# A change to a kernel

A Trainium2 kernel in raw Bass. Each change is traced through the code before it is run; then its result is given, and at the end why.

## The inputs

From the reference program:

~~~python
D_MODEL = 2048
BATCH = 1
SEQ = 256
DEPTH = 2
GRID_W = 64
CTX_LEN = 256
N_EVEN = (DEPTH + 1) // 2
N_ODD = DEPTH // 2
POOL_WINDOWS = (2, 4, 8, 16)
N_POOL = 4
POOL_W = D_MODEL // 2
POOL_GROUP = POOL_W // N_POOL
RWKV_W = D_MODEL // 2
RWKV_HEAD = 64
RWKV_HEADS = RWKV_W // RWKV_HEAD
LORA_W = 64
GN_EPS = 64e-5
ATT_HEADS = 16
HEAD_DIM = D_MODEL // ATT_HEADS
KV_HEADS = 4
GROUP = ATT_HEADS // KV_HEADS
ATT_W = ATT_HEADS * HEAD_DIM
KV_W = KV_HEADS * HEAD_DIM
AXIS_DIM = HEAD_DIM // 2
ROPE_THETA = 10000.0
Q_BLOCK = 128
EV_GATE_W = POOL_W + RWKV_W
EV_IN = POOL_W + 3 * RWKV_W + 4 * LORA_W + EV_GATE_W
EV_SPLITS = (POOL_W, POOL_W + RWKV_W, POOL_W + 2 * RWKV_W, POOL_W + 3 * RWKV_W,
             POOL_W + 3 * RWKV_W + 2 * LORA_W, POOL_W + 3 * RWKV_W + 4 * LORA_W)
OD_IN = ATT_W + 2 * KV_W + ATT_W
DEEPNORM_ALPHA = (2 * DEPTH) ** 0.25
DEEPNORM_BETA = (8 * DEPTH) ** -0.25
DEPTH_2 = 1
N_MEM = 256
D_MIX = D_MODEL
GROUP_W = D_MIX // 4
GLA_HEADS = 4
def setup_inputs(seed=0):
    out = dict(first_inputs(seed))
    for name, value in second_inputs(seed + 1).items():
        if name != "x":
            out[name + "_2"] = value
    return out
def setup_inputs(seed=0):
    import zlib
    import numpy as np
    out = dict(_drawn_inputs(seed))
    spreads = {}
    factors = {'c_ctx': 2.729,
     'mod_b': 8.0,
     'pool_scale': 8.0,
     'rw_mu_lora': 4.712,
     'rw_w2': 8.0,
     'rw_a0': 8.0,
     'rw_k_k': 8.0,
     'rw_k_a': 7.379,
     'rw_gn_g': 8.0,
     'rw_gn_b': 8.0,
     'q_norm_g': 8.0,
     'k_norm_g': 8.0,
     'gla_gk_b_2': 5.535,
     'gla_norm_g_2': 8.0,
     'hy_ffn_b1_2': 8.0,
     'hy_ffn_b2_2': 7.44,
     'hy_sin_freq_2': 8.0,
     'grp_norm_g_2': 4.238,
     'mem_norm_g_2': 8.0,
     'final_norm_g_2': 2.741}
    for name, (base, spread) in spreads.items():
        noise = np.random.default_rng([zlib.crc32(name.encode()), seed]).standard_normal(out[name].shape)
        drawn = base * np.exp(spread * noise) if base else spread * noise
        out[name] = __import__('jax').numpy.asarray(drawn.astype(out[name].dtype))
    for name, factor in factors.items():
        out[name] = (out[name] * factor).astype(out[name].dtype)
    return out
~~~

## The kernel

This version passes the check below. Parts that the changes do not touch are left out, as marked.

~~~python
from contextlib import ExitStack
import numpy as np
import concourse.bass as bass
from concourse import mybir
F32 = mybir.dt.float32
F32R = mybir.dt.float32r
ALU = mybir.AluOpType
ACT = mybir.ActivationFunctionType
AXX = mybir.AxisListType.X
P = 128
D = 2048
KT = D // P
T = 256
# ... lines 14 to 30 left out
DFF = 5632
FT = DFF // P
# ... lines 33 to 38 left out
    at, cols, off = {}, [], 0
    for name, a in parts:
        a = np.asarray(a, np.float64)
        full = np.zeros((P, a.shape[1]))
        full[: a.shape[0]] = a
        at[name] = (off, a.shape[1])
# ... lines 45 to 73 left out
        lo, hi = np.clip(t - w // 2, 0, T), np.clip(t - w // 2 + w, 0, T)
# ... lines 75 to 112 left out
    feats = np.concatenate([tt[:, None], np.cos(fa), -np.sin(fa)], 1)
# ... lines 114 to 123 left out
VECS = [
# ... lines 125 to 133 left out
for _n, _, _w in VECS:
# ... lines 135 to 141 left out
    cols = [np.asarray(x[key], np.float32).reshape(-1, P).T for _, key, _ in VECS]
# ... lines 143 to 151 left out
MUL, ADD, SUB, POW = ALU.mult, ALU.add, ALU.subtract, ALU.pow
# ... lines 153 to 156 left out
    def __init__(self, items):
        self.items, self.n = items, 0
# ... lines 159 to 162 left out
    def __init__(self, ap, base, end):
        self.ap, self.at, self.end = ap, base, end
    def take(self, n):
        a, self.at = self.at, self.at + n
# ... lines 167 to 169 left out
    def __init__(self):
        self.named, self.counts, self.sems = {}, {}, {}
    def again(self, sems):
        self.counts, self.sems = {}, sems
    def at(self, *name):
        return self.named.get(name) or self.unknown(name)
# ... lines 176 to 179 left out
    def then_inc(self, sem, n):
        return self
class Eng:
    def __init__(self, e, table, sem):
        self.e, self.table, self.sem, self.had, self.tail = e, table, sem, {}, None
    def on(self, sem):
        self.sem = sem
    def n(self, *names, sem=None, by=1):
        s = sem or self.sem
        c = self.table.counts[s] = self.table.counts.get(s, 0) + by
        for name in names:
            self.table.named[name] = (s, c)
        if sem is None:
            self.tail = (s, c)
        return self.table.sems.get(s), by
    def here(self, *name):
        self.table.named[name] = self.tail
    def last(self):
        return self.tail
    def wait_ge(self, sem, count):
        if self.e is not None and self.had.get(sem, 0) < count:
            self.had[sem] = count
            self.e.wait_ge(self.table.sems[sem], count)
    def tt(self, o, a, b, op):
        return Nothing() if self.e is None else self.e.tensor_tensor(o, a, b, op)
    def ts(self, o, a, s1, s2, op0, op1=None):
        if self.e is None:
            return Nothing()
        return self.e.tensor_scalar(o, a, s1, None, op0) if op1 is None else self.e.tensor_scalar(o, a, s1, s2, op0, op1)
    def stt(self, o, a, s, b, op0, op1):
        return Nothing() if self.e is None else self.e.scalar_tensor_tensor(o, a, s, b, op0, op1)
# ... lines 211 to 216 left out
    def add_up(self, o, a):
        return Nothing() if self.e is None else self.e.tensor_reduce(o, a, AXX, ADD)
# ... lines 219 to 226 left out
    def act(self, o, a, f, scale=1.0, bias=0.0, accum=None):
        if self.e is None:
            return Nothing()
        if accum is not None:
            return self.e.activation(o, a, f, bias=bias, scale=scale, accum_out=accum)
        return self.e.activation(o, a, f, bias=bias, scale=scale)
    def mm(self, o, l, r, start, stop):
        return Nothing() if self.e is None else self.e.matmul(o, l, r, start=start, stop=stop)
# ... lines 235 to 238 left out
class Piece:
    def __init__(self, slot, use, base, m, n, after):
        self.slot, self.use, self.base, self.m, self.n, self.after = slot, use, base, m, n, after
        self.name = (slot, use)
class Group:
    def __init__(self, act_, kt, tiles, w, c0, n, kind, args, done, is_feats, order):
        self.act, self.kt, self.tiles, self.w, self.c0, self.n = act_, kt, tiles, w, c0, n
        self.kind, self.args, self.done, self.feats = kind, args, done, is_feats
        self.order = order or list(range(0, kt, 4))
        self.banks = None
    def row(self, k):
        return self.order[k // 4] + k % 4
class Sum:
    def __init__(self, c0, kind, *args):
        self.c0, self.kind, self.args, self.bank = c0, kind, args, None
class Blocks:
    def __init__(self, number, piece, off, last, blocks):
        self.number, self.piece, self.off, self.last, self.blocks = number, piece, off, last, blocks
        self.part = number % 3
class Unit:
    def __init__(self, group, k, m, half, last_half):
        self.group, self.k, self.m, self.half, self.last_half = group, k, m, half, last_half
        self.piece = self.number = self.part = None
# ... lines 262 to 273 left out
class Lane:
    def __init__(self, take):
        t = take
        self.r, self.v, self.kp, self.t1 = (t(256) for _ in range(4))
        self.AR = t(512).rearrange("p (c a t) -> p c a t", c=2, a=2)
        self.B, self.K = t(256), t(256)
        fd = t(512)
        self.BDf, self.KDf = fd[:, 0:256], fd[:, 256:512]
        self.Vt = t(256).rearrange("p (c h n) -> p c h n", c=2, h=2)
        self.S = [t(64), t(64)]
        self.dc = t(16)
        o = t(3584)
        q = lambda a: o[:, a:a + 256]
        self.rs, self.sq, self.k, self.lw, self.bc, self.ag, self.kk, self.bb = (q(256 * i) for i in range(8))
        self.BE = o[:, 2048:2560]
        self.E = o[:, 2560:3328]
        self.E3 = [self.E[:, 256 * i:256 * i + 256] for i in range(3)]
        self.E2D = q(3328)
        hc = lambda ap: ap.rearrange("p (h c a n) -> p h c a n", h=2, c=2, a=2)
        self.LR, self.KR = hc(o[:, 0:512]), hc(o[:, 512:1024])
        self.X = o[:, 1024:1536].rearrange("p (c h n) -> p c h n", c=2, h=2)
        self.Xf = o[:, 1024:1536]
        self.BKD = o[:, 1536:2048]
        self.BD = o[:, 1536:1792].rearrange("p (c h n) -> p c h n", c=2, h=2)
        self.KD = o[:, 1792:2048].rearrange("p (c h n) -> p c h n", c=2, h=2)
# ... lines 299 to 304 stand in the diff
        self.x = x.rearrange("p (k t) -> p k t", k=k)
        self.raw = [self.x[:, i, :] for i in range(k)]
        t = self.x.shape[2]
        four = lambda ap: [R(ap[:, i * t:(i + 4) * t]).rearrange("p (k t) -> p k t", k=4) for i in range(0, k, 4)]
        lo4, hi4 = four(x), four(hi)
        self.lo = [lo4[i // 4][:, i % 4, :] for i in range(k)]
        self.hi = [hi4[i // 4][:, i % 4, :] for i in range(k)]
    def cols(self, k, tl=None):
        c = slice(0, self.x.shape[2]) if tl is None else slice(tl * P, tl * P + P)
        return self.hi[k][:, c], self.lo[k][:, c]
class Tiles(Pair):
    def __init__(self, name, lo, hi, R):
        self.name, self.raw = name, lo
        self.lo, self.hi = [R(a) for a in lo], [R(a) for a in hi]
    def cols(self, k, tl=None):
        c = slice(0, self.raw[k].shape[1]) if tl is None else slice(tl * P, tl * P + P)
        return self.hi[k][:, c], self.lo[k][:, c]
def whole(n):
    return (n + LINE - 1) // LINE * LINE
def layout(nc, ctx, I, out):
    M = Memory()
    M.I, M.out = I, out
# ... lines 327 to 332 left out
    M.bank = [ctx.enter_context(nc.psum_tensor(f"bank{i}", [P, 512], F32))[:] for i in range(2)]
    lanes = [ctx.enter_context(nc.psum_tensor(f"lane{i}", [P, 1536], F32))[:] for i in range(2)]
    M.bank += [a[:, 512 * i:512 * i + 512] for a in lanes for i in range(3)]
    M.pair = [a[:, 0:1024].rearrange("p (b n) -> p b n", b=2) for a in lanes]
    M.cm = sb("cm", cm_np.shape[1])[:, 0:cm_np.shape[1]]
    M.vec = sb("vec", NVEC)[:, 0:NVEC]
    M.vx = sb("vx", 16)[:, 0:16]
    M.smod = sb("smod", KT * 32)[:]
    M.smv = M.smod.rearrange("p (k s) -> p k s", s=32)
    M.mrows = sb("mrows", 512)[:]
    M.modv = sb("modv", 192)[:]
    M.omu = sb("omu", 48)[:, 0:48]
    M.gnb = sb("gnb", 8)[:, 0:8]
    M.small = sb("small", 64)[:]
    M.st2 = sb("st2", 64)[:]
    M.ring = sb("ring", RING * PIECE)[:]
    fixed = [cm_np.shape[1], NVEC, 16, KT * 32, 512, 192, 48, 8, 64, 64, RING * PIECE]
    free_words = (53140 - sum(whole(n) for n in fixed)) // LINE * LINE
    arena_at = nc.sbuf_base
    assert arena_at % (4 * LINE) == 0
    arena = sb("arena", free_words)
    views = {}
    def R(ap):
        key = ap.offset, ap.shape[1]
        if key not in views:
            views[key] = nc.alloc_sbuf_tensor_at(f"r{key[0]}_{key[1]}", [P, key[1]], F32R, offset=arena_at + 4 * key[0])
        return views[key][:]
    at = lambda o, n: arena[:, o:o + n]
    XR = free_words - 3 * PIECE
    XK = 20480
    M3 = XK + 2 * D
    MF, RT, GAP = 8192, 12288, 16384
    M.R, M.at = R, at
# ... lines 366 to 368 left out
    M.C = C
    M.ident, M.nh = C("ident"), C("neghalf")
    M.SI = [M.cm[:, cm_at[f"sc{d}"][0]:cm_at[f"sc{d}"][0] + 128] for d in range(2)]
    M.vcol = lambda name, i: M.vec[:, VEC_AT[name][0] + i:VEC_AT[name][0] + i + 1]
    M.v0 = lambda n, w: M.vec[:, VEC_AT[n][0]:VEC_AT[n][0] + w]
    M.w0h, M.a0h, M.omka, M.ps_h = M.small[:, 0:16], M.small[:, 16:32], M.small[:, 32:40], M.small[:, 48:56]
    M.mv = [M.modv[:, 96 * l:96 * l + 96].rearrange("p (f s) -> p f s", s=2) for l in range(2)]
    M.mb = [M.vec[:, VEC_AT["mod_b"][0] + 48 * l:VEC_AT["mod_b"][0] + 48 * l + 48] for l in range(2)]
# ... lines 377 to 379 left out
    M.modcol = modcol
    sp = Space(arena, 0, free_words)
    M.h0 = Pair("h0", sp.take(KT * SEQ2), sp.take(KT * SEQ2), KT, R)
    M.hT = M.h0.x
    mark_mix = KT * SEQ2 + 8 * SEQ2
    M.mix_r = at(KT * SEQ2, 8 * SEQ2).rearrange("p (k t) -> p k t", k=8)
    M.lora = [sp.take(256).rearrange("p (j n) -> p j n", j=2) for _ in range(2)]
    lraw = sp.take(2 * 516)
    M.tw, M.ta = sp.take(512), sp.take(512)
    seg2 = lambda ap: ap.rearrange("p (s t) -> p s t", s=2)
    M.wd_p, M.ad_p = seg2(lraw[:, 0:516]), seg2(lraw[:, 516:1032])
    M.rkv = [[seg2(sp.take(516)) for _ in range(3)] for _ in range(2)]
    M.sg = [sp.take(512) for _ in range(2)]
    M.o_d = [lraw[:, 0:512], lraw[:, 512:1024]]
    lanes_at = sp.at
    M.lane = [Lane(sp.take), Lane(sp.take)]
# ... lines 396 to 400 left out
    M.stretch = stretch
    M.stage = [sp.take(512) for _ in range(2)]
    M.spill = nc.dram_tensor("spill", [16, P, 512], F32, kind="Internal").ap()
    M.spill_mix = nc.dram_tensor("spill_mix", [8, P, 512], F32, kind="Internal").ap()
    assert sp.at <= XR, (sp.at, XR)
    M.parts = [(R(at(XR + i * PIECE, PIECE // 2)), R(at(XR + i * PIECE + PIECE // 2, PIECE // 2))) for i in range(3)]
    sp.at = mark_mix
    M.mix_p = sp.take(8 * SEQ2).rearrange("p (k t) -> p k t", k=8)
    M.x_tm = sp.take(4 * D).rearrange("p (t n) -> p t n", t=4)
    mark_pool = sp.at
    M.cpool = sp.take(cp_np.shape[1])
    M.cnt = [M.cpool[:, cp_at[f"cnt{g}"][0]:cp_at[f"cnt{g}"][0] + T].unsqueeze(1).to_broadcast([P, 2, T]) for g in range(4)]
    M.poolw = sp.take(2048).rearrange("p (g k n) -> p g k n", g=4, k=2)
    lo_at = [mark_mix + k * SEQ2 if k < 8 else KT * SEQ2 + (k - 8) * SEQ2 for k in range(KT)]
    M.mix = Tiles("mix", [at(lo_at[k], SEQ2) for k in range(KT)], [at(k * SEQ2, SEQ2) for k in range(KT)], R)
    PADW = 272
    M.edges = sp.take(24 * PADW).rearrange("p (s t) -> p s t", s=24)
    M.apad = [M.edges[:, 2 * i:2 * i + 2, :] for i in range(8)]
    M.sums = [[M.edges[:, 16 + 4 * j + 2 * i:18 + 4 * j + 2 * i, :] for i in range(2)] for j in range(2)]
    M.sgp = at(0, 8 * 512).rearrange("p (f t) -> p f t", f=8)
    assert sp.at + 2048 <= XR
    M.pooled = [[seg2(sp.take(512)) for _ in range(2)] for _ in range(2)]
    sp = Space(arena, mark_pool, XR)
    M.lng, M.lnb = sp.take(D), sp.take(D)
    M.dtmp = sp.take(512)
    lnst = sp.take(128)
    sp.at = XK + 2 * D + 3 * 2048
    M.gbc = [sp.take(D) for _ in range(2)]
    M.lnq = [lnst[:, 32 * tl:32 * tl + 32] for tl in range(4)]
    half_of = lambda side: lambda o: at(o + T * (1 - side), T)
    lat, ctx_ = half_of(LAT), half_of(CTX)
    M.h1l = Tiles("h1l", [lat(o) for o in lo_at], [lat(k * SEQ2) for k in range(KT)], R)
    M.h1c = Tiles("h1c", [ctx_(o) for o in lo_at], [ctx_(k * SEQ2) for k in range(KT)], R)
    M.xk = M.x_tm[:, 2:4, :]
    sp = Space(arena, XK + 2 * D, XR)
    M.ksb = sp.take(4 * 512).rearrange("p (t n) -> p t n", t=4)
    M.vsb = sp.take(4 * 512).rearrange("p (t n) -> p t n", t=4)
    M.kT = sp.take(4 * 512).rearrange("p (h t) -> p h t", h=4)
    qsb_ = sp.take(2 * D)
    M.qsb = qsb_.rearrange("p (t n) -> p t n", t=2)
    M.rtmp = [sp.take(512) for _ in range(3)]
    M.crope = sp.take(cr_np.shape[1])
    M.rope = lambda nm, tl, x: M.crope[:, cr_at[nm][0] + tl * 64 + 32 * x:cr_at[nm][0] + tl * 64 + 32 * x + 32] \
        .unsqueeze(1).to_broadcast([P, 4, 32])
    M.qg, M.kg = sp.take(P), sp.take(P)
    M.st1 = sp.take(64)
    M.gtmp = [sp.take(T) for _ in range(2)]
    M.gF = Tiles("gF", [ctx_(o) for o in lo_at], [qsb_[:, k * T:k * T + T] for k in range(KT)], R)
    M.qT = at(0, 2 * 4096).rearrange("p (h s t) -> p h s t", h=16, s=2)[:, :, 0, :]
    M.pS = [at(16384 + 512 * i, 512) for i in range(4)]
# ... lines 451 to 457 stand in the diff
    cx = M.cx = sp.take(cx_np.shape[1])
    def X_(name, k=None, rows=P):
        a, n = cx_at[name]
        return cx[0:rows, a:a + n] if k is None else cx[:, a + k * T:a + (k + 1) * T]
# ... lines 462 to 515 left out
    M.urow = rtm_[:, 0:3072].rearrange("p (t n) -> p t n", t=2)
    f2 = lambda ap: ap.rearrange("p (f n) -> p f n", f=2)
# ... lines 518 to 524 stand in the diff
    M.qF = at(M3, 4096).rearrange("p (k t) -> p k t", k=KT)
    M.oF = Pair("oF", at(MF, 4096), at(M3 + 4096, 4096), KT, R)
    M.pX = [at(RT + T * i, T) for i in range(2)]
# ... lines 528 to 535 stand in the diff
    M.gate = {"gbc0": M.gbc[0], "gbc1": M.gbc[1], "gb1": M.gb1}
    g0 = lambda gain: VEC_AT["mem_g"][0] if gain == "mem_g" else VEC_AT["norm_g"][0] + gain
# ... lines 538 to 548 left out
def order_of_work():
    order = []
    def step(*s):
        order.append(s)
# ... lines 553 to 608 left out
    def first_blocks(q, pcs):
        rows_ = lambda sums: [(sm, 4 * q + k) for sm in sums for k in range(4)]
        us = [blocks(pcs[0], 0, True, rows_(firsts[0:2])), blocks(pcs[1], 0, False, rows_(firsts[2:4])),
# ... lines 612 to 635 left out
    def unit(d, hp, seg):
        n = 2 * hp + seg
        t = unit_turns[d]
        pair = lambda: [bank(p) for p in pair_turns[d]]
# ... lines 640 to 705 left out
    def products():
        halves, split_ = [], []
# ... lines 708 to 743 left out
    def fill(n):
        share[0] += n
        while share[0] >= 1 and sources:
# ... lines 747 to 749 left out
            end = next(sources[i], "none")
# ... lines 751 to 772 left out
    def feats(act_, kt, w, c0, kind, args=(), done=None):
# ... lines 774 to 821 left out
    def unit_products(u):
        g = u.group
        if u.k == 0:
# ... lines 825 to 830 stand in the diff
                g.done()
# ... lines 832 to 1303 left out
def tensor_program(pe, M, order):
# ... lines 1305 to 1547 left out
    def times_w(u):
        g = u.group
        hi, lo = (a[:, 0:u.m * g.n].rearrange("p (k n) -> p k n", k=u.m) for a in M.parts[u.part])
        if u.k == 0:
            for b in g.banks:
                fresh(b)
        pe.wait_ge(*at("w", u.number))
        end = u.k + u.m == g.kt
        for j in range(u.m):
            k = u.k + j
            for b, f in zip(g.banks, g.tiles):
# ... lines 1559 to 1578 stand in the diff
        pe.wait_ge(*at(f"poolw{g}"))
# ... lines 1580 to 1598 left out
    def h1(name, ft, b):
        t0 = 2 if name == "h1l" else 0
# ... lines 1601 to 1632 left out
    def rms_turned(dst, ft, gain, b, after):
        turn4(b, [M.rtm[:, tl, (ft + j) * P:(ft + j + 1) * P] for j in range(2) for tl in range(2)],
              ("rn", dst, 0, ft // 4), ("rn", dst, 1, ft // 4))
    def lr_turned(b):
# ... lines 1637 to 1642 left out
    def gla_ready():
        pe.here("rtm_read")
    def gl_gate(d, hp, i, b):
# ... lines 1646 to 1652 left out
    def gl_scores(d, hp, i, b, b2):
# ... lines 1654 to 1661 left out
    def gl_states(d, hp, i, b):
# ... lines 1663 to 1672 left out
    def gl_out(d, hp, i, h, c, b):
# ... lines 1674 to 1682 left out
    def to_mix(what, gain, j, b):
# ... lines 1684 to 1686 left out
    def fn_channels(tl, g2, b):
# ... lines 1688 to 1693 left out
    def fn_tokens(tl, b):
# ... lines 1695 to 1710 left out
    def sc_out(b):
# ... lines 1712 to 1717 left out
    def hy_one(b):
# ... lines 1719 to 1722 left out
    def hy_two(b):
# ... lines 1724 to 1727 left out
    def hy_taps(tl, n, b):
# ... lines 1729 to 1734 left out
    def hy_filter(m, side_, o, f, b):
# ... lines 1736 to 1740 left out
    def hy_rows(tl, n, b):
        turn4(b, [M.ucv[:, 4 * n + j, tl * P:tl * P + P] for j in range(4)])
    def hy_there(o, m, f, b):
# ... lines 1744 to 1763 left out
    def kv_done():
# ... lines 1765 to 1772 stand in the diff
        i.then_inc(*pe.n(("full", *b)))
    def x_turned(h, b):
        turn4(b, [M.pX[qt][:, k * P:k * P + P] for k in range(2) for qt in range(2)], ("pX", h, 0), ("pX", h, 1))
    def x_values(h, j, b):
# ... lines 1777 to 1782 left out
    def ff_go():
        pe.here("ff", "pe")
    def load_fg():
# ... lines 1786 to 1796 left out
def vector_program(v, M, order):
    at = v.table.at
    def mark(name):
# ... lines 1800 to 1806 left out
    def full(b):
        v.wait_ge(*at("full", *b))
    def own():
        v.wait_ge(*v.last())
# ... lines 1811 to 1843 left out
    def ev_split(u):
        hi, lo = M.parts[u.part]
# ... lines 1846 to 2015 left out
    def split_w(u):
        hi, lo = (a[:, 0:u.m * u.group.n].rearrange("p (k n) -> p k n", k=u.m) for a in M.parts[u.part])
# ... lines 2018 to 2097 left out
    def norm_root(key, i, st):
        v.wait_ge(*at("ln_pow", key, i))
        v.stt(st[:, 27:28], st[:, 24:25], -1.0, st[:, 26:27], MUL, MUL).then_inc(*v.n(("ln_st", key, i)))
# ... lines 2101 to 2104 left out
    def norm_gain(key, q, i, xt, g, b):
        c = slice(q * 512, q * 512 + 512)
        v.wait_ge(*at("ln_x", key, q, i))
        v.tt(xt[:, c], xt[:, c], g[:, c], MUL).then_inc(*v.n())
        own()
        v.tt(xt[:, c], xt[:, c], b[:, c], ADD).then_inc(*v.n((key, q, i)))
# ... lines 2111 to 2119 left out
    def h1(name, ft, b):
# ... lines 2121 to 2125 left out
        v.ts(p.raw[ft + 1], M.bank[b[0]][:, T:2 * T], M.modcol(1, SCALE, ft + 1, side), M.modcol(1, SHIFT, ft + 1, side),
             MUL, ADD).then_inc(*v.n(("free", *b), ("h1_odd", name, ft)))
        split(name, ft)
# ... lines 2129 to 2134 stand in the diff
    def behind_h1():
        for e in ENGINES:
            v.wait_ge(*at("h1", e))
    def to_q(b, tl, n):
        if tl % 2:
            copied(b, M.qsb[:, tl, n * 512:n * 512 + 512])
# ... lines 2141 to 2204 left out
    def gate_heads(b, f, n):
# ... lines 2206 to 2229 left out
    def rms(dst, src, tl, after, summed):
# ... lines 2231 to 2233 left out
        if summed:
# ... lines 2235 to 2244 left out
            for i in sums:
                v.add_up(M.st2[:, 4 * i:4 * i + 1], M.st2[:, 44 + 4 * i:48 + 4 * i]).then_inc(*v.n())
# ... lines 2247 to 2255 left out
        for q in (1, 3):
            c_ = slice(q * 512, q * 512 + 512)
            v.ts(M.rtm[:, tl, c_], x[:, tl, c_], r, None, MUL).then_inc(*v.n(("rn", dst, tl, q)))
    def rms_turned(dst, ft, gain, b, after):
        p = M.pairs[dst]
        v.wait_ge(*at("hi", dst, ft + 1))
        for j in range(2):
            v.stt(p.lo[ft + j], M.bank[b[0]][:, j * T:j * T + T], M.gain(gain, ft + j), p.hi[ft + j], MUL, SUB) \
                .then_inc(*v.n((dst, ft + j), *([("free", *b)] if j else [])))
# ... lines 2265 to 2270 stand in the diff
        if i == 0:
# ... lines 2272 to 2275 left out
        v.ts(M.gk, M.bank[b[0]][:, 0:T], M.vcol("gk_b", d * 2 + hp), None, ADD).then_inc(*v.n(("free", *b), ("gl_gk", i)))
    def gl_decay(d, hp, i):
        v.wait_ge(*at("gl_ln", i))
        v.ts(M.gk, M.gk, 0.0, None, ALU.min).then_inc(*v.n())
# ... lines 2280 to 2282 left out
        v.ts(M.gk, M.gk, 1.0 / 16.0, None, MUL).then_inc(*v.n())
# ... lines 2284 to 2288 left out
    def gl_spread(d, hp, i):
# ... lines 2290 to 2298 left out
        v.ts(M.gx4[1], M.gx4[0], -1.0, None, MUL).then_inc(*v.n())
        v.tt(c4(M.gx4[2]), lstb, g4, SUB).then_inc(*v.n())
        v.cp(M.gx4[3], M.gbc_).then_inc(*v.n(("gl_x", i)))
# ... lines 2302 to 2308 stand in the diff
            r = slice(64 * h, 64 * h + 64)
# ... lines 2310 to 2312 left out
    def gl_scores(d, hp, i, b, b2):
# ... lines 2314 to 2317 left out
    def gl_states(d, hp, i, b):
# ... lines 2319 to 2328 left out
    def gl_out(d, hp, i, h, c, b):
# ... lines 2330 to 2338 left out
    def gl_norm(tl):
# ... lines 2340 to 2343 left out
        v.add_up(r, h4(M.gsq)).then_inc(*v.n())
# ... lines 2345 to 2353 left out
        v.stt(M.gsq, M.gsq, 1.0, gt, ADD, MUL).then_inc(*v.n())
# ... lines 2355 to 2367 stand in the diff
        if g2:
# ... lines 2369 to 2373 left out
    def rms_512(src, dst, col, key, b=None):
        v.wait_ge(*at("r5_sq", *key))
        root(M.st2[:, col + 1:col + 2], M.st2[:, col:col + 1], 1.0 / 512, RMS_EPS, "r5_in", *key)
        v.wait_ge(*at("r5_pow", *key))
        v.ts(dst, src, M.st2[:, col + 1:col + 2], None, MUL).then_inc(*v.n(key, *([("free", *b)] if b else [])))
    def fn_tokens(tl, b):
        rms_512(M.bank[b[0]], M.fo[:, tl, :], 20 + 2 * tl, ("fo", tl), b)
    def conv3(dst, src, wname, i, n, *names):
        v.ts(dst, src[:, 0:T], M.vcol(wname, i), None, MUL).then_inc(*v.n())
        own()
        v.stt(dst, src[:, 1:T + 1], M.vcol(wname, n + i), dst, MUL, ADD).then_inc(*v.n())
        own()
        v.stt(dst, src[:, 2:T + 2], M.vcol(wname, 2 * n + i), dst, MUL, ADD).then_inc(*v.n(*names))
    def sc_conv(f):
        us = M.us
        v.wait_ge(*at("uh_zeros"))
        own()
        v.tt(M.chp[:, 1:257], us[:, 4 + f, :], us[:, 8 + f, :], MUL).then_inc(*v.n())
# ... lines 2392 to 2394 left out
        v.tt(us[:, f, :], us[:, f, :], us[:, 8 + f, :], MUL).then_inc(*v.n(("sc_y", f)))
    def sc_root(b):
# ... lines 2397 to 2400 left out
    def sc_out(b):
# ... lines 2402 to 2409 left out
    def add_x(b, tl, what, n, junk):
# ... lines 2411 to 2434 left out
    def hy_one(b):
        sine(M.hs[0:64, :], b, 1, 1)
    def hy_two(b):
        sine(M.hs[0:64, :], b, 2, 2)
    def hy_taps(tl, n, b):
# ... lines 2440 to 2448 left out
    def hy_sides(o, tl):
# ... lines 2450 to 2456 left out
    def hy_filter(m, side_, o, f, b):
# ... lines 2458 to 2460 left out
    def hy_rows(tl, n, b):
        if n % 2:
            copied(b, M.urow[:, tl, n * 512:n * 512 + 512], ("urow", tl, n))
    def hy_there(o, m, f, b):
# ... lines 2465 to 2494 left out
    def hy_norm(tl):
        rms_512(M.urow[:, tl, 0:512], M.Yr[:, tl, :], 28 + 2 * tl, ("hy_fin", tl))
# ... lines 2497 to 2505 stand in the diff
            v.wait_ge(*at("mem_done", "act"))
            copied(b, M.memr[:, tl, n * 512:n * 512 + 512])
# ... lines 2508 to 2517 stand in the diff
        if h:
            v.wait_ge(*at("x_read", h - 1))
        soft_rows(b, T, M.pX[qt], float(512) ** -0.5, M.st2[:, 32 + 4 * qt:36 + 4 * qt], ("pX", h, qt))
    def x_values(h, j, b):
        f = 4 * h + j
        v.wait_ge(*at("hi", "oF", f))
        v.tt(M.oF.lo[f], M.bank[b[0]][:, 0:T], M.oF.hi[f], SUB).then_inc(*v.n(("oF", f), ("free", *b)))
    def x4_done():
# ... lines 2526 to 2542 stand in the diff
        v.wait_ge(*at("fg"))
# ... lines 2544 to 2546 left out
    def last_sum(tl):
# ... lines 2548 to 2550 left out
        v.add_up(c, M.st2[:, 44 + 4 * tl:48 + 4 * tl]).then_inc(*v.n())
        own()
        root(r, c, 1.0 / D, RMS_EPS, "fin_in", tl)
    def finish(tl):
        r = M.st2[:, 41 + 2 * tl:42 + 2 * tl]
        v.wait_ge(*at("fin_pow", tl))
        if tl == 0:
            v.ts(M.xk[:, tl, 0:1536], M.xk[:, tl, 0:1536], r, None, MUL).then_inc(*v.n(("result", tl, 0)))
        c_ = slice(1536, 2048)
        v.stt(M.xk[:, tl, c_], M.xk[:, tl, c_], r, M.fg[:, c_], MUL, MUL).then_inc(*v.n(("result", tl, 1)))
    take = {f.__name__: f for f in (
        start, mod_col, h0, ev_split, lora_shift, gate_in, shift, kk_sum, keys, P_LR, KR, double, solve, QY, GH, state, centre,
# ... lines 2563 to 2569 stand in the diff
        if s[0] in take:
            take[s[0]](*s[1:])
def scalar_program(a, M, order):
    at = a.table.at
    def mark(name):
# ... lines 2575 to 2579 left out
    def full(b):
        a.wait_ge(*at("full", *b))
    def own():
        a.wait_ge(*a.last())
    def copied(b, dst, *names, scale=1.0):
        full(b)
        a.act(dst, M.bank[b[0]][:, 0:dst.shape[-1]], ACT.Copy, scale=scale).then_inc(*a.n(("free", *b), *names))
    def start():
        a.on("act_even")
        a.wait_ge(*at("vec"))
        for i, cv in enumerate(("c", "c_ctx")):
            if i:
                a.wait_ge(*at("mod_s", 0))
            a.act(M.vx, M.v0(cv, 16), ACT.Tanh, scale=0.5).then_inc(*a.n(("mod_tanh", i)))
# ... lines 2594 to 2834 left out
    def gate_heads(b, f, n):
# ... lines 2836 to 2864 left out
    def rms(dst, src, tl, after, summed):
# ... lines 2866 to 2875 left out
        for q in (0, 2):
            c_ = slice(q * 512, q * 512 + 512)
            a.act(M.rtm[:, tl, c_], x[:, tl, c_], ACT.Copy, scale=r).then_inc(*a.n(("rn", dst, tl, q)))
    def rms_turned(dst, ft, gain, b, after):
# ... lines 2880 to 2882 left out
        for j in range(2):
            a.act(p.hi[ft + j], M.bank[b[0]][:, j * T:j * T + T], ACT.Copy, scale=M.gain(gain, ft + j)) \
                .then_inc(*a.n(("hi", dst, ft + j)))
    def lr_in(b, tl):
        copied(b, M.lrr[:, tl, :], ("lrr", tl))
    def lr_turned(b):
# ... lines 2889 to 2896 stand in the diff
    def gla_ready():
        a.here("gla_ready", "act")
    def gl_gate(d, hp, i, b):
# ... lines 2900 to 2906 left out
        a.act(M.gab, M.gab, ACT.Exp, scale=-1.0).then_inc(*a.n())
        own()
        a.act(M.gab, M.gab, ACT.Ln, bias=1.0).then_inc(*a.n(("gl_ln", i)))
    def gl_spread(d, hp, i):
# ... lines 2911 to 2914 left out
    def gl_scores(d, hp, i, b, b2):
        full(b2)
        a.wait_ge(*at("gla_zeros"))
# ... lines 2918 to 2921 left out
    def gl_norm(tl):
        a.wait_ge(*at("gl_gain", tl))
        a.act(M.gsq, M.vg[:, tl, 512:1024], ACT.Tanh, scale=0.5).then_inc(*a.n(("gl_tanh", tl)))
    def to_mix(what, gain, j, b):
        f0 = {"gla": 0, "fnet": 4, "hyena": 8}[what]
        full(b)
        for i in range(2):
# ... lines 2929 to 2942 stand in the diff
            dv = M.uc[:, tl].rearrange("p a (g n) -> p g a n", g=4)[:, 0:2]
            for j in range(2):
                a.act(dv[:, j], M.bank[b[0]][:, j * T:j * T + T].rearrange("p (a n) -> p a n", a=2), ACT.Copy) \
                    .then_inc(*a.n(("uc", tl, g2), *([("free", *b)] if j else [])))
    def fn_tokens(tl, b):
# ... lines 2948 to 2959 stand in the diff
    def add_x(b, tl, what, n, junk):
        if junk is not None:
# ... lines 2962 to 2968 left out
    def hy_one(b):
        sine(1)
    def hy_two(b):
# ... lines 2972 to 2975 left out
    def hy_taps(tl, n, b):
# ... lines 2977 to 2983 left out
    def hy_sides(o, tl):
        a.wait_ge(*at("hy_sum", o, tl))
        a.act(M.fb(tl, o)[1], M.wins[tl], ACT.Copy).then_inc(*a.n(("hy_side", o, tl)))
    def hy_filter(m, side_, o, f, b):
# ... lines 2988 to 2990 left out
    def hy_rows(tl, n, b):
        if n % 2 == 0:
            copied(b, M.urow[:, tl, n * 512:n * 512 + 512], ("urow", tl, n))
    def hy_there(o, m, f, b):
        if f == 0:
            if o:
                a.wait_ge(*at("hy_z", 0, 1))
            copied(b, {"hc": M.Zr, "zi": M.Zi}[m][:, f, :], ("there", o, m, f))
    def hy_norm(tl):
        a.wait_ge(*at("hy_z", 1, tl))
        a.wait_ge(*at("hy_z", 1, 1))
        a.act(M.Yr[:, tl, :], M.urow[:, tl, 0:512], ACT.Square, accum=M.st2[:, 28 + 2 * tl:29 + 2 * tl]) \
# ... lines 3003 to 3012 stand in the diff
            a.wait_ge(*at("mem_done", "act"))
# ... lines 3014 to 3026 stand in the diff
        exps(b, T, M.pX[qt], float(512) ** -0.5, M.st2[:, 32 + 4 * qt:36 + 4 * qt], ("pX", h, qt))
    def x_turned(h, b):
# ... lines 3029 to 3031 left out
        a.act(M.pXT, M.bank[b[0]].rearrange("p (k q) -> p k q", k=2), ACT.Copy).then_inc(*a.n(("free", *b), ("pXT", h)))
    def x_values(h, j, b):
        f = 4 * h + j
        full(b)
        a.act(M.oF.hi[f], M.bank[b[0]][:, 0:T], ACT.Copy).then_inc(*a.n(("hi", "oF", f)))
    def ff_go():
# ... lines 3038 to 3049 stand in the diff
    def finish(tl):
        if tl == 1:
            a.wait_ge(*at("x_gain", 2, 1))
            a.wait_ge(*at("fin_pow", tl))
            a.act(M.xk[:, tl, 0:1536], M.xk[:, tl, 0:1536], ACT.Copy, scale=M.st2[:, 41 + 2 * tl:42 + 2 * tl]) \
                .then_inc(*a.n(("result", tl, 0)))
    take = {f.__name__: f for f in (
# ... lines 3057 to 3065 stand in the diff
            take[s[0]](*s[1:])
def pool_program(g, M, order):
    at = g.table.at
    def mark(name):
# ... lines 3070 to 3074 left out
    def power(o, *name):
        g.tt(o, o, M.nh.to_broadcast(list(o.shape)), POW).then_inc(*g.n(name))
# ... lines 3077 to 3089 left out
    def keys(d, n, b):
# ... lines 3091 to 3096 left out
        g.tt(s.AR[:, :, 1, :], c2(s.r), c2(s.E3[0]), MUL).then_inc(*g.n(("R", d, n)))
# ... lines 3098 to 3177 left out
    def gl_gate(d, hp, i, b):
        if i == 0:
            g.here("gl", i, "pool")
    def gl_norm(tl):
# ... lines 3182 to 3222 left out
def program(nc, I, out):
    with ExitStack() as ctx:
# ... lines 3225 to 3231 left out
        table.again({s: ctx.enter_context(nc.semaphore(f"s_{s}")) for s in table.counts})
# ... lines 3233 to 3274 left out
~~~

## The check

Each version is built for the chip and then run in the instruction-level simulator with its race detector on. The run must end, and the outputs must be finite and agree with the reference within bounds. A version can fail by a data race, a semaphore race, a deadlock, NaN or inf, wrong values, a read of memory that it has not written, or a refusal by the build. The simulator fills memory that was never written with NaN and refuses most reads of bytes that still belong to an earlier tile.

## Change 1, to the kernel above

~~~diff
--- before.py
+++ after.py
@@ -299,6 +299,19 @@
         self.Z = [o[:, a:a + 768].rearrange("p (c h x n) -> p c h x n", c=2, h=2, x=3) for a in (2048, 2816)]
         self.G, self.DI, self.Q = q(2048), q(2304), q(2560)
         self.y, self.yc, self.ysq = q(2816), q(3072), q(3328)
+class Halves:
+    def __init__(self, name, both, k, R):
+        n = both.shape[1] // 2
+        t = n // k
+        self.name = name
+        self.x = both[:, 0:n].rearrange("p (k t) -> p k t", k=k)
+        self.raw = [self.x[:, i, :] for i in range(k)]
+        r = R(both).rearrange("p (s k t) -> p s k t", s=2, k=k)
+        self.lo, self.hi = ([r[:, s, i, :] for i in range(k)] for s in range(2))
+        self.both = [r[:, :, i, :] for i in range(k)]
+    def cols(self, k, tl=None):
+        c = slice(0, self.x.shape[2]) if tl is None else slice(tl * P, tl * P + P)
+        return self.hi[k][:, c], self.lo[k][:, c]
 class Pair:
     def __init__(self, name, x, hi, k, R):
         self.name = name
@@ -451,7 +464,7 @@
     M.pT = [at(16384 + 2048 + 1024 * i, 1024).rearrange("p (k q) -> p k q", k=4) for i in range(2)]
     M.gb1 = at(XK + 2 * D, D)
     M.lng1, M.lnb1 = at(XK + 3 * D, D), at(XK + 4 * D, D)
-    M.hF = Pair("hF", at(0, 4096), at(4096, 4096), KT, R)
+    M.hF = Halves("hF", at(0, 8192), KT, R)
     rtm_ = at(RT, 4096)
     M.rtm = rtm_.rearrange("p (t n) -> p t n", t=2)
     sp = Space(arena, M3, XR)
@@ -518,7 +531,7 @@
     M.Zr = f2(rtm_[:, 3072:4096])
     M.Zi, M.Yr, M.Yi = (f2(ucv_[:, 1024 * i:1024 * i + 1024]) for i in range(3))
     M.tm = [uhp_[:, 0:512], uhp_[:, 512:1024]]
-    M.mT = Pair("mT", at(M3, 4096), at(M3 + 4096, 4096), KT, R)
+    M.mT = Halves("mT", at(M3, 8192), KT, R)
     M.memr = at(M3 + 8192, 4096).rearrange("p (t n) -> p t n", t=2)
     M.memx = at(4096, 4096).rearrange("p (t n) -> p t n", t=2)
     M.kF = at(GAP, 4096).rearrange("p (k t) -> p k t", k=KT)
@@ -528,8 +541,9 @@
     M.pXT = at(RT + 2 * T, 2 * T).rearrange("p (k q) -> p k q", k=2)
     M.junk = [at(RT + 1024, 512), at(4096, 512)]
     M.ff = Pair("ff", at(MF, FT * T), at(M3, FT * T), FT, R)
-    M.ftmp = [at(MF + FT * T + T * i, T) for i in range(2)]
+    M.ftmp, M.utmp = ([at(MF + FT * T + T * i, T) for i in p] for p in ((0, 1), (2, 3)))
     M.fg = at(0, D)
+    M.fused = ("hF0", "hF16", "hF32", "mT")
     M.pairs = {"mix": M.mix, "h1l": M.h1l, "h1c": M.h1c, "gF": M.gF, "hF0": M.hF, "hF16": M.hF, "hF32": M.hF, "mF": M.mF,
                "mT": M.mT, "oF": M.oF, "ff": M.ff}
     M.diag = {"dtmp": M.dtmp, "rtmp1": M.rtmp[1]}
@@ -825,6 +839,9 @@
             g.banks = [bank(g.turn) for _ in g.tiles]
         step("times_w", u)
         if u.k + u.m == g.kt:
+            if g.kind == "ff_gate":
+                for b, f in zip(g.banks, g.tiles):
+                    step("ff_gate_in", b, 4 * g.args[0] + f)
             for b, f in zip(g.banks, g.tiles):
                 step(g.kind, b, f, *g.args)
             if g.done:
@@ -1559,20 +1576,25 @@
                 pair, tl = (("h1c", f) if f < 2 else ("h1l", f - 2)) if g.act == "h1a" else (g.act, f)
                 kk = g.row(k)
                 pe.wait_ge(*at(pair, kk))
-                if g.feats:
+                if g.feats and pair in M.fused:
                     c = slice(f * P, f * P + P)
-                    r_hi, r_lo = M.pairs[pair].cols(kk)
-                    l_hi, l_lo = hi[:, j, c], lo[:, j, c]
-                    o = M.bank[b[0]][:, 0:T]
+                    pe.mm(M.bank[b[0]].rearrange("p (s t) -> p s t", s=2), hi[:, j, c], M.pairs[pair].both[kk], k == 0, False)
+                    i = pe.mm(M.bank[b[0]][:, 0:T], lo[:, j, c], M.pairs[pair].hi[kk], False, k == g.kt - 1)
                 else:
-                    l_hi, l_lo = M.pairs[pair].cols(kk, tl)
-                    r_hi, r_lo = hi[:, j, :], lo[:, j, :]
-                    o = M.bank[b[0]][:, 0:g.n]
-                pe.mm(o, l_hi, r_hi, k == 0, False)
-                pe.mm(o, l_hi, r_lo, False, False)
-                i = pe.mm(o, l_lo, r_hi, False, k == g.kt - 1)
+                    if g.feats:
+                        c = slice(f * P, f * P + P)
+                        r_hi, r_lo = M.pairs[pair].cols(kk)
+                        l_hi, l_lo = hi[:, j, c], lo[:, j, c]
+                        o = M.bank[b[0]][:, 0:T]
+                    else:
+                        l_hi, l_lo = M.pairs[pair].cols(kk, tl)
+                        r_hi, r_lo = hi[:, j, :], lo[:, j, :]
+                        o = M.bank[b[0]][:, 0:g.n]
+                    pe.mm(o, l_hi, r_hi, k == 0, False)
+                    pe.mm(o, l_hi, r_lo, False, False)
+                    i = pe.mm(o, l_lo, r_hi, False, k == g.kt - 1)
                 if j == u.m - 1 and (end or f == g.tiles[-1]):
-                    names = [("full", *b)] if end else []
+                    names = [("halves" if g.feats and pair in M.fused else "full", *b)] if end else []
                     i.then_inc(*pe.n(*names, *([("used", u.number)] if f == g.tiles[-1] else [])))
     def pool_mix(g, i, b):
         fresh(b)
@@ -1765,8 +1787,8 @@
         pe.here("kv", "pe")
     def x_scores(h, qt, b):
         fresh(b)
+        pe.wait_ge(*at("xq", h, "dve"))
         for e in ("act", "dve"):
-            pe.wait_ge(*at("xq", h, e))
             pe.wait_ge(*at("kv", e))
         for j in range(4):
             i = pe.mm(M.bank[b[0]][:, 0:T], M.qF[:, 4 * h + j, qt * P:qt * P + P], M.kF[:, 4 * h + j, :], j == 0, j == 3)
@@ -2129,6 +2151,9 @@
         split(name, ft + 1)
     def h1_done():
         v.here("h1", "dve")
+    def folded(b, dst, *names):
+        v.wait_ge(*at("halves", *b))
+        v.add_up(dst, M.bank[b[0]].rearrange("p (s t) -> p t s", s=2)).then_inc(*v.n(("free", *b), *names))
     def copied(b, dst, *names):
         full(b)
         v.cp(dst, M.bank[b[0]][:, 0:dst.shape[-1]]).then_inc(*v.n(("free", *b), *names))
@@ -2265,6 +2290,11 @@
     def vg_in(b, tl, n):
         if tl % 2:
             copied(b, M.vg[:, tl, 512 * n:512 * n + 512])
+    def qk_in(b, f):
+        folded(b, M.qk[:, f, :])
+        if f < 2:
+            own()
+            v.ts(M.qk[:, f, :], M.qk[:, f, :], 0.125, None, MUL).then_inc(*v.n())
     def gla_ready():
         v.here("gla_ready", "dve")
     def gl_gate(d, hp, i, b):
@@ -2302,7 +2332,7 @@
     def gl_keys(d, hp, i):
         q_, k_ = M.qk[:, hp, :], M.qk[:, 2 + hp, :]
         v.wait_ge(*at("gl_e", i))
-        v.wait_ge(*at("gla_ready", "act"))
+        v.wait_ge(*at("gla_ready", "dve"))
         v.wait_ge(*at("gla_zeros"))
         v.tt(M.qe, q_, M.gx4[0], MUL).then_inc(*v.n())
         for h in range(2):
@@ -2355,13 +2385,16 @@
         own()
         v.stt(oa, oa, 0.5, M.gsq, MUL, MUL).then_inc(*v.n(("gl_fin", tl)))
     def us_in(b, f, n):
-        if f % 2:
-            v.wait_ge(*at("rtm_read"))
-            copied(b, M.us[:, 4 * n + f, :])
+        v.wait_ge(*at("rtm_read"))
+        folded(b, M.us[:, 4 * n + f, :])
     def uf_in(b, f):
-        if f % 2:
-            v.wait_ge(*at("gla_zeros"))
-            copied(b, M.uf[:, f, :])
+        v.wait_ge(*at("gla_zeros"))
+        folded(b, M.uf[:, f, :])
+    def uh_in(b, f, n):
+        v.wait_ge(*at("uh_zeros"))
+        if n:
+            v.wait_ge(*at("uh_read", n - 1, f))
+        folded(b, M.uhp[f][:, 1:257], ("uh", n, f))
     def local_ready():
         v.cp(M.uf2, M.uf).then_inc(*v.n(("uf2",)))
     def fn_channels(tl, g2, b):
@@ -2497,9 +2530,8 @@
     def mem_done():
         v.here("mem_done", "dve")
     def kf_in(b, f, n):
-        if f % 2:
-            v.wait_ge(*at("mF_read"))
-            copied(b, M.kF[:, 4 * n + f, :])
+        v.wait_ge(*at("mF_read"))
+        folded(b, M.kF[:, 4 * n + f, :])
     def vr_in(b, tl, n):
         if tl % 2:
             v.wait_ge(*at("mem_done", "dve"))
@@ -2508,10 +2540,9 @@
     def kv_done():
         v.here("kv", "dve")
     def xq_in(b, f, n):
-        if f % 2:
-            for e in ("dve", "act", "pe"):
-                v.wait_ge(*at("kv", e))
-            copied(b, M.qF[:, 4 * n + f, :])
+        for e in ("dve", "act", "pe"):
+            v.wait_ge(*at("kv", e))
+        folded(b, M.qF[:, 4 * n + f, :])
     def xq_done(h):
         v.here("xq", h, "dve")
     def x_scores(h, qt, b):
@@ -2526,17 +2557,21 @@
         v.here("x4")
     def ff_go():
         v.here("ff", "dve")
+    def ff_gate_in(b, c):
+        for e in ("dve", "act", "pe"):
+            v.wait_ge(*at("ff", e))
+        folded(b, M.ff.x[:, c, :], ("ff_in", c))
     def ff_gate(b, f, n):
         c = 4 * n + f
-        for e in ("dve", "act", "pe"):
-            v.wait_ge(*at("ff", e))
         v.wait_ge(*at("ff_tanh", c))
-        v.stt(M.ff.x[:, c, :], M.ftmp[f % 2], 1.0, M.bank[b[0]][:, 0:T], ADD, MUL).then_inc(*v.n(("free", *b), ("ff_g", c)))
+        v.stt(M.ff.x[:, c, :], M.ftmp[f % 2], 1.0, M.ff.x[:, c, :], ADD, MUL).then_inc(*v.n(("ff_g", c)))
     def ff_up(b, f, n):
         c = 4 * n + f
-        full(b)
-        v.wait_ge(*at("ff_g", c))
-        v.stt(M.ff.x[:, c, :], M.ff.x[:, c, :], 0.5, M.bank[b[0]][:, 0:T], MUL, MUL).then_inc(*v.n(("free", *b), ("ff_u", c)))
+        if c >= 2:
+            v.wait_ge(*at("ff_u", c - 2))
+        folded(b, M.utmp[f % 2])
+        own()
+        v.stt(M.ff.x[:, c, :], M.ff.x[:, c, :], 0.5, M.utmp[f % 2], MUL, MUL).then_inc(*v.n(("ff_u", c)))
         split("ff", c)
     def x_gain(n):
         c_ = slice(512 * n, 512 * n + 512)
@@ -2563,7 +2598,7 @@
         read_out, combine, first_done, split_w, split, pool, pool_mix, pool_done, gate_diag, add_first, ctx_done,
         norm0, norm0_q, h1, h1_done, to_q, to_k, to_v, k_rows, v_rows, q_rows, hn_square, hn_gain, hn_turn, hn_turned, hn_done, scores, soften,
         values, gate_heads, add_second, attended, norm1, rms, rms_turned, vg_in, gla_ready, gl_gate, gl_decay, gl_spread, gl_keys,
-        gl_scores, gl_states, gl_out, gl_norm, us_in, uf_in, local_ready, fn_channels, fn_tokens, sc_conv, sc_root, sc_out,
+        gl_scores, gl_states, gl_out, gl_norm, us_in, uf_in, uh_in, ff_gate_in, qk_in, local_ready, fn_channels, fn_tokens, sc_conv, sc_root, sc_out,
         uh_conv, add_x, x3_done, hy_one, hy_two, hy_taps, hy_sides, hy_filter, hy_rows, hy_there, hy_times, hy_back, hy_norm,
         mem_done, kf_in, vr_in, kv_done, xq_in, xq_done, x_scores, x_values, x4_done, ff_go, ff_gate, ff_up, x_gain, last_sum, finish, fence, mark)}
     for s in order:
@@ -2889,8 +2924,6 @@
         full(b)
         for d in range(2):
             a.act(M.lr[d][0:16, :], M.bank[b[0]][0:16, d * T:d * T + T], ACT.Copy).then_inc(*a.n(("free", *b), ("lr",)))
-    def qk_in(b, f):
-        copied(b, M.qk[:, f, :], scale=0.125 if f < 2 else 1.0)
     def vg_in(b, tl, n):
         if tl % 2 == 0:
             copied(b, M.vg[:, tl, 512 * n:512 * n + 512])
@@ -2929,14 +2962,6 @@
             scale = 1.0 if what == "gla" else M.vcol("grp_g", gain * 4 + j + i)
             a.act(M.mF.x[:, f0 + j + i, :], M.bank[b[0]][:, i * T:i * T + T], ACT.Copy, scale=scale) \
                 .then_inc(*a.n(*([("free", *b)] if i else [])))
-    def us_in(b, f, n):
-        if f % 2 == 0:
-            a.wait_ge(*at("rtm_read"))
-            copied(b, M.us[:, 4 * n + f, :])
-    def uf_in(b, f):
-        if f % 2 == 0:
-            a.wait_ge(*at("gla_zeros"))
-            copied(b, M.uf[:, f, :])
     def fn_channels(tl, g2, b):
         if g2 == 0:
             full(b)
@@ -2948,12 +2973,6 @@
         full(b)
         a.act(M.fo[:, tl, :], M.bank[b[0]], ACT.Square, accum=M.st2[:, 20 + 2 * tl:21 + 2 * tl]) \
             .then_inc(*a.n(("r5_sq", "fo", tl)))
-    def uh_in(b, f, n):
-        full(b)
-        a.wait_ge(*at("uh_zeros"))
-        if n:
-            a.wait_ge(*at("uh_read", n - 1, f))
-        a.act(M.uhp[f][:, 1:257], M.bank[b[0]][:, 0:T], ACT.Copy).then_inc(*a.n(("free", *b), ("uh", n, f)))
     def load_fg():
         a.wait_ge(*at("gate_up_read"))
         a.dma(M.fg, row(M.I["final_norm_g_2"])).then_inc(*a.n(("fg",), sem="ld_fg", by=16))
@@ -3003,10 +3022,6 @@
             .then_inc(*a.n(("r5_sq", "hy_fin", tl)))
     def mem_done():
         a.here("mem_done", "act")
-    def kf_in(b, f, n):
-        if f % 2 == 0:
-            a.wait_ge(*at("mF_read"))
-            copied(b, M.kF[:, 4 * n + f, :])
     def vr_in(b, tl, n):
         if tl % 2 == 0:
             a.wait_ge(*at("mem_done", "dve"))
@@ -3014,13 +3029,6 @@
             copied(b, M.memr[:, tl, n * 512:n * 512 + 512])
     def kv_done():
         a.here("kv", "act")
-    def xq_in(b, f, n):
-        if f % 2 == 0:
-            for e in ("dve", "act", "pe"):
-                a.wait_ge(*at("kv", e))
-            copied(b, M.qF[:, 4 * n + f, :])
-    def xq_done(h):
-        a.here("xq", h, "act")
     def x_scores(h, qt, b):
         if h:
             a.wait_ge(*at("x_read", h - 1))
@@ -3038,12 +3046,10 @@
         a.here("ff", "act")
     def ff_gate(b, f, n):
         c = 4 * n + f
-        full(b)
-        for e in ("dve", "act", "pe"):
-            a.wait_ge(*at("ff", e))
+        a.wait_ge(*at("ff_in", c))
         if c >= 2:
             a.wait_ge(*at("ff_g", c - 2))
-        a.act(M.ftmp[f % 2], M.bank[b[0]][:, 0:T], ACT.Tanh, scale=0.5).then_inc(*a.n(("ff_tanh", c)))
+        a.act(M.ftmp[f % 2], M.ff.x[:, c, :], ACT.Tanh, scale=0.5).then_inc(*a.n(("ff_tanh", c)))
     def ff_up(b, f, n):
         c = 4 * n + f
         split("ff", c, ("ff_u", c))
@@ -3057,9 +3063,9 @@
         start, mod_row, h0, ev_split, lora_in, lora_shift, rkv_in, gate_in, shift, kk_sum, gn_sum, state, turn_AV, double, KV, turn_BK, solve, centre, read_out,
         combine, spill_out, first_done, split_w, pool, pool_done, gate_row, norm0_q, h1, h1_done, to_q, to_k, to_v,
         k_rows, v_rows, q_rows, hn_square, hn_scale, k_turned, q_turned, scores, p_turned, gate_heads, attended, norm1, rms,
-        rms_turned, lr_in, lr_turned, qk_in, vg_in, gla_ready, gl_gate, gl_spread, gl_scores, gl_norm, to_mix, us_in, uf_in,
-        fn_channels, fn_tokens, uh_in, load_fg, add_x, hy_one, hy_two, hy_taps, hy_sides, hy_filter, hy_rows, hy_there, hy_norm,
-        mem_done, kf_in, vr_in, kv_done, xq_in, xq_done, x_scores, x_turned, x_values, ff_go, ff_gate, ff_up, finish, fence, mark)}
+        rms_turned, lr_in, lr_turned, vg_in, gla_ready, gl_gate, gl_spread, gl_scores, gl_norm, to_mix,
+        fn_channels, fn_tokens, load_fg, add_x, hy_one, hy_two, hy_taps, hy_sides, hy_filter, hy_rows, hy_there, hy_norm,
+        mem_done, vr_in, kv_done, x_scores, x_turned, x_values, ff_go, ff_gate, ff_up, finish, fence, mark)}
     take["split"] = split_step
     for s in order:
         if s[0] in take:
~~~

### Trace

1. Hunks in order.
   - `Halves`: one R view over low and high halves, plus `both[k]`, a [128, 2, 256] view.
   - `M.hF` and `M.mT` become `Halves` at words 0..8191 and M3..M3+8191.
   - `M.utmp` adds two 256-word buffers; `M.fused` names four activations.
   - `unit_products` adds a `ff_gate_in` step per tile before `ff_gate`.
   - `times_w` uses two matmuls for fused feature groups and signals `halves`.
   - PE `x_scores` drops the ACT half of `xq`.
   - Vector gains `folded`, `qk_in`, `uh_in`, `ff_gate_in`, and takes all tiles of `us_in`, `uf_in`, `kf_in`, `xq_in`; `gl_keys` waits on `dve`; `ff_gate` and `ff_up` change.
   - Scalar loses those handlers and `xq_done`; its `ff_gate` reads SBUF. The two `take` lists follow.

2. `Halves` layout. For hF, n = 4096, k = 16, t = 256. `r = R(both).rearrange("p (s k t) -> p s k t", s=2, k=k)` puts s=0 at words 0..4095 and s=1 at 4096..8191. The generator unpacks s=0 into `lo`, s=1 into `hi`. The old `Pair` had x (also lo) at 0 and hi at 4096, so addresses agree, and `x` is the first half. For k=15, lo is 3840..4095 and hi 7936..8191. mT runs 24576..32767, and `memr` starts at M3+8192. No new overlap. `lo`, `hi` and the matmul operand are all R views, so `rms_turned` still writes through F32R.

3. Arithmetic of the two matmuls. The first has stationary `hi[:, j, c]` (128 columns) and moving `both[kk]` (512 columns), writing the bank as [128, 2, 256]: columns 0..255 get Whi·lo, 256..511 get Whi·hi. The second adds Wlo·hi into 0..255. The fold sums three products, exactly the old three terms.

4. Do the accumulate bits survive? At k=0 the first matmul has start true; the Trainium skill's PSUM page says that clears the bits of the 2 KiB bank for the written quadrants and sets the written columns. All 512 are written, so the second matmul at k=0 adds on 0..255. At k=7 both add. At k=15 the stop flag is only on the 256-column matmul; that page says `last_mm` behaves as 0x0. Columns 256..511 finish with the earlier matmul, and the increment is on the later one; the TensorE page has matmuls completing in program order. Output is 512 fp32, exactly one bank, and each tile has its own `bank(g.turn)`.

5. `folded`: `p (s t) -> p t s` gives [128, 256, 2], reduced along the innermost axis to [128, 256]. One PSUM input on the Vector engine in fp32, SBUF output fp32: legal. It waits for `halves` and releases `free`. `uhp[f][:, 1:257]` is 256 wide, as are the others.

6. Does any consumer of a fused group still wait on `full`? The printed feature consumers `qk_in`, `us_in`, `uf_in`, `uh_in`, `kf_in`, `xq_in`, `ff_gate`, `ff_up` all fold now. `lr_in`, `vg_in` and `vr_in` take a token index `tl`, so their groups use the else branch and keep `full`. The `feats` call sites are left out, but signatures match this split.

7. `qk_in`: fold, `own()`, then scale by 0.125 for f = 0, 1; f = 2, 3 are keys, unscaled as before. `gl_keys` reads both and waits for `gla_ready` dve, whose tail follows those writes. Removed: the ACT wait, which also covered the even tile of `vg` that ACT writes and PE presumably reads in the left-out `gl_states`. Is that lost? `gl_keys` still waits for `gl_e`. That is produced after `gl_spread` in the step order, later than ACT's `gla_ready`, so on one ACT counter its count is the higher one and subsumes the dropped wait. The emitter of `gl_e` is left out, so the sameness of the counter is not printed; but `gl_ln`, which `gl_decay` awaits, is visibly an ACT increment made after `own()`, and it too comes after the vg copies. Covered either way on that counter.

8. `us_in` and `uf_in`: all f now carry the waits the odd tiles had, `rtm_read` and `gla_zeros`. `sc_conv` has `own()` before reading us. `local_ready` copies uf with no wait printed beside it: is this a new read-after-write? Tile f=3 was already Vector's and the last written, so the old copy needed the same ordering for it; the intermediate waiting steps sit in left-out order lines. Adding f=0 and f=2 before f=3 on the same counter needs no later wait than f=3 does.

9. `uh_in` moves to Vector with `uh_zeros` and `uh_read` for n-1. `uh_conv` is also Vector. `uh_in(n, f)` ahead of `uh_conv(n-1, f)` in step order would be a self-deadlock. Printed `unit_products` emits the inputs then `g.done()`; the `uh` group's call is left out, and nothing printed shows the inverted order. Data reaches `uh_conv` under the same name `("uh", n, f)`.

10. Memory side: `kf_in` retains `mF_read`. `xq_in` retains three `kv` waits before overwriting M3, where mT was. ACT's `kv` mark remains, after `vr_in`. PE `x_scores` waits for `xq` dve, and Vector now writes every qF tile; no printed reader of the removed ACT name remains. kF is covered by the dve `kv` mark.

11. Feed-forward, group n=0, c=0..3. Vector folds c0..c3 into `ff.x`, posting `ff_in`, after the three `ff` waits. ACT waits for `ff_in` c, writes `ftmp[c%2]`; c=2 needs `ff_g` 0. Vector's `ff_gate` 0 waits only for `ff_tanh` 0, so c2's wait resolves: no cycle. In-place `ff.x` is ordered after Vector's own fold and ACT's read, since `ff_tanh` follows `ff_in`. Index 4·args[0]+f equals 4n+f; for n=10, f=3 it is 43, the last tile. The dropped ACT `ff` waits are implied through `ff_in`.

12. `ff_up`: `utmp[f%2]` waits for `ff_u` c-2, the prior reader. Then `own()` waits for the fold's count; on Vector's counter that also contains the earlier `ff_g` c, replacing the dropped wait. ACT split still awaits `ff_u`.

13. Space: ff occupies 8192..19455, ftmp 19456..19967, utmp 19968..20479. XK starts at 20480, so xk is untouched. utmp lies over the last kF tile; the `ff` pe wait precedes Vector's first write there.

14. Forecast: no printed fault. The riskiest changed access is the ACT-written vg after the dropped wait in `gl_keys`, closed by `v.wait_ge(*at("gl_e", i))`. Residual risk lies in left-out orders for `uh_conv` and counters. A pass is expected.

Verdict before the run: it passes the check (chance of passing: 76 in 100).

### Result

The version passed the check. It also gave the right result on a Trainium2 chip.

## Why change 1 passed

A near version read memory that it had not written, or went out of bounds:

~~~text
RuntimeError: Attempt to read data for sbuf tensor r256_24576_205 (id: 174) accessed memory that's potentially conflicting with
  - r12544_256_95 (line 307, 
~~~

From that version to this one (the hunks that bear on the fault; 11 others are left out):

~~~diff
--- before.py
+++ after.py
@@ -300,21 +300,20 @@
         self.G, self.DI, self.Q = q(2048), q(2304), q(2560)
         self.y, self.yc, self.ysq = q(2816), q(3072), q(3328)
-class Rounded:
-    def __init__(self, nc, base):
-        self.nc, self.base, self.views = nc, base, {}
-    def span(self, o, n):
-        if (o, n) not in self.views:
-            self.views[o, n] = self.nc.alloc_sbuf_tensor_at(f"r{o}_{n}", [P, n], F32R, offset=self.base + 4 * o)
-        return self.views[o, n][:]
-    def __call__(self, ap):
-        return self.span(ap.offset, ap.shape[1])
-    def side_by_side(self, a, b):
-        o, step = min(a.offset, b.offset), abs(a.offset - b.offset)
-        return self.span(o, 2 * step).rearrange("p (s n) -> p s n", s=2)[:, :, 0:a.shape[1]]
+class Halves:
+    def __init__(self, name, both, k, R):
+        n = both.shape[1] // 2
+        t = n // k
+        self.name = name
+        self.x = both[:, 0:n].rearrange("p (k t) -> p k t", k=k)
+        self.raw = [self.x[:, i, :] for i in range(k)]
+        r = R(both).rearrange("p (s k t) -> p s k t", s=2, k=k)
+        self.lo, self.hi = ([r[:, s, i, :] for i in range(k)] for s in range(2))
+        self.both = [r[:, :, i, :] for i in range(k)]
+    def cols(self, k, tl=None):
+        c = slice(0, self.x.shape[2]) if tl is None else slice(tl * P, tl * P + P)
+        return self.hi[k][:, c], self.lo[k][:, c]
 class Pair:
     def __init__(self, name, x, hi, k, R):
         self.name = name
-        t0 = x.shape[1] // k
-        self.both = lambda i: R.side_by_side(x[:, i * t0:i * t0 + t0], hi[:, i * t0:i * t0 + t0])
         self.x = x.rearrange("p (k t) -> p k t", k=k)
         self.raw = [self.x[:, i, :] for i in range(k)]
@@ -330,5 +329,4 @@
     def __init__(self, name, lo, hi, R):
         self.name, self.raw = name, lo
-        self.both = lambda i: R.side_by_side(lo[i], hi[i])
         self.lo, self.hi = [R(a) for a in lo], [R(a) for a in hi]
     def cols(self, k, tl=None):
@@ -367,5 +365,10 @@
     assert arena_at % (4 * LINE) == 0
     arena = sb("arena", free_words)
-    R = Rounded(nc, arena_at)
+    views = {}
+    def R(ap):
+        key = ap.offset, ap.shape[1]
+        if key not in views:
+            views[key] = nc.alloc_sbuf_tensor_at(f"r{key[0]}_{key[1]}", [P, key[1]], F32R, offset=arena_at + 4 * key[0])
+        return views[key][:]
     at = lambda o, n: arena[:, o:o + n]
     XR = free_words - 3 * PIECE
@@ -462,5 +465,5 @@
     M.gb1 = at(XK + 2 * D, D)
     M.lng1, M.lnb1 = at(XK + 3 * D, D), at(XK + 4 * D, D)
-    M.hF = Pair("hF", at(0, 4096), at(4096, 4096), KT, R)
+    M.hF = Halves("hF", at(0, 8192), KT, R)
     rtm_ = at(RT, 4096)
     M.rtm = rtm_.rearrange("p (t n) -> p t n", t=2)
@@ -539,6 +542,7 @@
     M.junk = [at(RT + 1024, 512), at(4096, 512)]
     M.ff = Pair("ff", at(MF, FT * T), at(M3, FT * T), FT, R)
-    M.ftmp = [at(MF + FT * T + T * i, T) for i in range(2)]
+    M.ftmp, M.utmp = ([at(MF + FT * T + T * i, T) for i in p] for p in ((0, 1), (2, 3)))
     M.fg = at(0, D)
+    M.fused = ("hF0", "hF16", "hF32", "mT")
     M.pairs = {"mix": M.mix, "h1l": M.h1l, "h1c": M.h1c, "gF": M.gF, "hF0": M.hF, "hF16": M.hF, "hF32": M.hF, "mF": M.mF,
                "mT": M.mT, "oF": M.oF, "ff": M.ff}
~~~

The easiest place to break is the 512-column moving operand: one access pattern must cover a low and a high tile that used to be separate float32r tensors. `r = R(both).rearrange(...)` keeps it right. `lo`, `hi` and `both` are slices of one tensor, so what `rms_turned` writes to `p.hi` and `p.lo` is read under the same tensor.

The near version built a second tensor over the same bytes in `side_by_side`. `r256_24576` starts at word 256 with 2·12288 words. Its second block starts at 256+12288 = 12544, which is exactly `r12544_256`, the low half tile of one of the `h1l`/`h1c` pairs for k=0 (`lo_at[0]` = 12288, plus 256). The read through the wide tensor thus met bytes belonging to another tensor, and the simulator refused it. The rule comes from the message and the stated check. The message is cut off, so that this pair is the whole cause is likely.

This version limits fusing to `M.fused`, whose members are `M.hF` and `M.mT`, both `Halves`; other feature groups keep three matmuls and `full`. The arithmetic holds because the first matmul at k=0 has start true and writes all 512 columns, so later ones add.

The trace in hindsight. Step 2 came closest ("`lo`, `hi` and the matmul operand are all R views") but did not say that they must be one tensor; step 14 named vg as the riskiest access instead. Steps 3, 4 and 5 soundly close the sum, the accumulate bits and the fold. Step 13 is false: "utmp lies over the last kF tile". Words 19968..20479 are 512 words, the last two kF tiles, k=14 and 15; the ordering it cites still covers both. Steps 7, 8 and 9 rested on left-out lines: the emitter of `gl_e`, the waits before `local_ready`, the order of `uh_conv`. The pass shows no fault there in the order that ran. Step 6 did not examine `gate_heads`, which also takes a tile index `f` and whose handlers the change leaves as they were.

To carry over. When a change joins two buffers into one operand through an aliased view, check that the writers use the same tensor as the new reader: this simulator refused a wide alias over bytes held by a narrower one, though the addresses lined up.
